# A change to a kernel

A Trainium2 kernel in raw Bass. Each change is traced through the code before it is run; then its result is given, and at the end why.

## The inputs

From the reference program:

~~~python
D_MODEL = 1024
BATCH = 1
SEQ = 256
DEPTH = 2
CHUNK = 64
N_MIXERS = 2
EPS = 1e-6
GDN_QK_HEADS = 8
GDN_V_HEADS = 16
GDN_HEAD_DIM = 128
GDN_QK_WIDTH = GDN_QK_HEADS * GDN_HEAD_DIM
GDN_V_WIDTH = GDN_V_HEADS * GDN_HEAD_DIM
GDN_CONV_CH = 2 * GDN_QK_WIDTH + GDN_V_WIDTH
GDN_IN_WIDTH = GDN_CONV_CH + GDN_V_WIDTH + 2 * GDN_V_HEADS
CONV_WIDTH = 4
FOX_HEADS = 16
FOX_HEAD_DIM = 64
FOX_WIDTH = FOX_HEADS * FOX_HEAD_DIM
FOX_IN_WIDTH = 4 * FOX_WIDTH + FOX_HEADS
Q_BLOCK = 128
N_LAYERS_A = (DEPTH + 1) // 2
N_LAYERS_B = DEPTH // 2
DEPTH_2 = 1
N_HEADS = 16
N_KV_HEADS = 2
GROUP = N_HEADS // N_KV_HEADS
HEAD_DIM = 64
WINDOW = 128
BLOCK = 128
ATTN_SCALE = 1.0 / math.sqrt(HEAD_DIM)
NEG_INF = -1e30
POOL_WINDOWS = (2, 4, 8, 16)
N_POOL_GROUPS = len(POOL_WINDOWS)
POOL_GROUP = 128
POOL_W = N_POOL_GROUPS * POOL_GROUP
Q_W = N_HEADS * HEAD_DIM
KV_W = N_KV_HEADS * HEAD_DIM
IN_W = Q_W + 2 * KV_W + POOL_W + 2 * D_MODEL
PEER_HEADS = 8
N_KEYS = 128
D_KEY = 256
def setup_inputs(seed=0):
    out = dict(first_inputs(seed))
    for name, value in second_inputs(seed + 1).items():
        if name != "x":
            out[name + "_2"] = value
    return out
def setup_inputs(seed=0):
    import zlib
    import numpy as np
    out = dict(_drawn_inputs(seed))
    spreads = {}
    factors = {'b_qn_w': 3.872, 'b_kn_w': 3.876, 'b_in_2': 2.671, 'attn_sinks_2': 6.22}
    for name, (base, spread) in spreads.items():
        noise = np.random.default_rng([zlib.crc32(name.encode()), seed]).standard_normal(out[name].shape)
        drawn = base * np.exp(spread * noise) if base else spread * noise
        out[name] = __import__('jax').numpy.asarray(drawn.astype(out[name].dtype))
    for name, factor in factors.items():
        out[name] = (out[name] * factor).astype(out[name].dtype)
    return out
~~~

## The kernel

This version passes the check below. Parts that the changes do not touch are left out, as marked.

~~~python
from contextlib import ExitStack
import concourse.bass as bass
from concourse import mybir
F32 = mybir.dt.float32
R32 = mybir.dt.float32r
B16 = mybir.dt.bfloat16
U32 = mybir.dt.uint32
ALU = mybir.AluOpType
ACT = mybir.ActivationFunctionType
AX_X = mybir.AxisListType.X
P = 128
D = 1024
KC = D // P
S = 256
# ... lines 15 to 17 left out
GQ = 8
# ... lines 19 to 41 left out
def program(nc, x, c, norm_w, ada_w, ada_b, a_w_in, a_conv_w, a_A_log, a_dt_bias, a_norm_w, a_w_out,
# ... lines 43 to 46 left out
    with ctx:
# ... lines 48 to 59 left out
        def at(off, n, tensor=AR):
            return tensor[:, off:off + n]
        RAW = [at(0, 2048, RAW01), at(2048, 2048, RAW01), at(28672, 2048), at(30720, 2048)]
        RAW = [r.rearrange("p (k n) -> p k n", k=KC) for r in RAW]
        X = at(0, 2048).rearrange("p (a n) -> p a n", a=TT)
        GATE = at(2048, 2048).rearrange("p (l n) -> p l n", l=2)
        BLK = at(4096, 8192).rearrange("p (b t) -> p b t", t=S)
        ZB = at(12288, 4096).rearrange("p (b t) -> p b t", t=S)
# ... lines 68 to 77 left out
        ones = small(128)
        ident16 = small(64).bitcast(B16)
# ... lines 80 to 82 left out
        COLS = small(238)
# ... lines 84 to 127 left out
        ada_free = sem("ada_free")
# ... lines 129 to 132 left out
        mod_T, mod_cols, mod_sum, gate_ready = (
# ... lines 134 to 142 left out
        g_sq, g_sum, g_ln, g_rn, g_norm, g_kqs, g_kk, g_k0, g_k0s, g_kks = (
            sem("g_sq"), sem("g_sum"), sem("g_ln"), sem("g_rn"), sem("g_norm"), sem("g_kqs"), sem("g_kk"), sem("g_k0"), sem("g_k0s"), sem("g_kks"))
        def pair(name):
            return [sem(f"{name}0"), sem(f"{name}1")]
        h_row, h_eg, h_dta, h_dt, h_lt, h_xt, h_xm, h_xT, h_vT, h_bv, h_kd = (
            sem("h_row"), sem("h_eg"), sem("h_dta"), sem("h_dt"), sem("h_lt"), sem("h_xt"),
            sem("h_xm"), sem("h_xT"), sem("h_vT"), sem("h_bv"), sem("h_kd"))
        h_p, h_pm, h_d, h_xx = sem("h_p"), sem("h_pm"), sem("h_d"), sem("h_xx")
        h_spread = sem("h_spread")
        h_at, h_qd = sem("h_at"), sem("h_qd")
        h_s3, h_c3, h_o, h_os, h_sq, h_oss, h_oln, h_orn, h_og, h_out = (
            sem("h_s3"), sem("h_c3"), sem("h_o"), sem("h_os"), sem("h_sq"), sem("h_oss"), sem("h_oln"),
            sem("h_orn"), sem("h_og"), sem("h_out"))
# ... lines 156 to 173 left out
        MOD_SLOT = (2, 0)
# ... lines 175 to 205 left out
        def nth(i, g, n=1, stage=0, stages=1, more=0):
            return 2 * n * stages * i + (2 * n * stage + n * (g + 1) + more)
        class Round:
            def __init__(self, at_):
                self.at, self.side = at_, at_ % 2
                self.q, self.k = BLK[:, at_, :], BLK[:, 8 + at_, :]
                self.v = [BLK[:, 16 + 2 * at_ + g, :] for g in range(2)]
                self.heads = [2 * at_, 2 * at_ + 1]
                self.sq, self.rn, self.sum = SQ[at_ == 1], RN[at_ == 1], ps[6 if at_ == 0 else 7][:, :]
            def count(self, each, more=0):
                return each * self.at + more
            def nth(self, g, n=1, stage=0, stages=1, more=0):
                return self.count(2 * n * stages, 2 * n * stage + n * (g + 1) + more)
# ... lines 219 to 231 left out
        CW, CN, CB, CP, CMX, CFF, CAN, CQN, CKN, CC = 0, 128, 144, 174, 178, 186, 194, 195, 196, 197
# ... lines 233 to 239 left out
        def bcast(ap, n):
            return ap.unsqueeze(1).broadcast_to([P, n, ap.shape[1]])
        off = [T0]
        def temp(n):
            off[0] += n
            assert off[0] <= T0 + 10496, off[0]
            return at(off[0] - n, n)
        def two(ap):
            return ap.rearrange("p (a b) -> p a b", a=2)
# ... lines 249 to 256 left out
        OS = [temp(256)]
        K0 = temp(128)
        KKs, KQs = two(temp(256)), two(temp(256))
        SQ.append(temp(512))
        DT, KKb, LT, AT, QD, BV, VN, S1h, KD, R1 = ([], [], [], [], [], [], [], [], [], [])
        for g_ in range(2):
            for lst, n in ((DT, 256), (KKb, 256), (LT, 256), (AT, 256), (QD, 128), (BV, 256), (VN, 256), (S1h, 128),
                           (KD, 128), (R1, 128)):
                lst.append(temp(n))
        LT, AT, QD, BV, KD = [LT], [AT], [QD], [BV], [KD]
        RN.append(temp(512))
        BV.append([RN[1][:, 0:256], RN[1][:, 256:512]])
        LT.append([temp(256) for g_ in range(2)])
        INVT = [ap.rearrange("p (m n) -> p m n", m=4) for ap in (temp(512), SQ[1])]
        SQo = VN
        BG3 = at(T0 + 10496, 256).bitcast(B16)
        BGR = AR[0:16, T0 + 9984:T0 + 10496]
        BGM = AR[0:16, T0 + 8192:T0 + 8448].bitcast(B16)
# ... lines 275 to 278 left out
        lvl = [LMASK[:, 16 * j + 896:16 * j + 912] for j in range(4)]
        nm1 = LMASK[:, 960:992]
        id32 = LMASK[:, 992:1024]
        XC_T = at(27648, 128).rearrange("p (m n) -> p m n", m=4)
        PC = at(27776, 128)
# ... lines 284 to 290 stand in the diff
            lst.append([temp(n) for g_ in range(2)])
        XC = temp(128).rearrange("p (m n) -> p m n", m=4)
        def left(ap, j):
            return ap.rearrange("p m (n h b) -> p m n h b", h=2, b=2 << j)[:, :, :, 0, :]
        def dense(ap, j):
            return ap.rearrange("p (m n b) -> p m n b", m=4, b=2 << j)
        A2 = [ps[0][:, 0:256], ps[1][:, 0:256]]
        B2 = [ps[0][:, 256:512], ps[1][:, 256:512]]
        ROWS = [ps[6], ps[7]]
        PA, PB, PBC = ps[2], ps[3], ps[3][:, 256:320]
        KKP, LOWC = ps[4][:, 0:256], ps[4][:, 256:384]
        KQP, K0P, MODP = ps[5][:, 0:256], ps[5][:, 256:384], ps[5][:, 384:386]
        DIAG = two(at(26880, 256))
        GATEW = [at(4096 + 2048 * u, 2048).rearrange("p (k n) -> p k n", k=KC) for u in range(4)]
        ADA_W = RAW + GATEW
# ... lines 306 to 309 left out
        aQ = two(at(aq + 1024, 512))
# ... lines 311 to 372 left out
        def _(sp):
            def load(base, i, u, w, col, rows=D):
# ... lines 375 to 380 left out
                sp.dma_start(RAW[raw_slot(base, u)][:, 0:k, :], src).then_inc(raw_in[raw_slot(base, u)], 16)
# ... lines 382 to 395 left out
            for w in (b_qn_w, b_kn_w):
                for half in range(2):
                    sp.dma_start(S2[r:r + 1, half * FD:half * FD + FD], w).then_inc(vec_in, 16)
# ... lines 399 to 446 left out
            for i in range(GQ):
# ... lines 448 to 452 left out
                sp.dma_start(RAW[slot], ada_w[1][:, TW * i:TW * i + TW].rearrange("(k p) n -> p k n", p=P)).then_inc(raw_in[slot], 16)
            for u, read, n in ((0, h_qd, GV), (2, h_vT, GV), (3, h_vT, GV), (1, h_s3, Round(GQ - 1).nth(1, 1, 2, 4))):
                if u == 1:
                    sp.wait_ge(raw_free, 8 + N_ADA + GQ - 1)
# ... lines 457 to 460 left out
            sp.wait_ge(raw_free, 8 + N_ADA + GQ)
# ... lines 462 to 482 left out
            def load_quads(u):
                sp.wait_ge(lo_ready, T_WQ + u - N_ADA - 3)
                slot = raw_slot(T_WQ, u)
                for q in range(4):
                    src = w_query[0, 256 * q:256 * q + 256, TW * u:TW * u + TW].rearrange("(k i) n -> i k n", i=32)
                    sp.dma_start(RAW[slot][32 * q:32 * q + 32, :, :], src).then_inc(raw_in[slot], 16)
# ... lines 489 to 525 left out
        def _(pool):
# ... lines 527 to 577 left out
            pool.tensor_tensor(WLO[:, 0, :, :], RAW[0], WHI[:, 0, :, :].bitcast(F32), ALU.subtract).then_inc(lo_ready, 1)
            def scores(r):
                pool.wait_ge(g_kqs, r.count(1, 1))
                if r.at >= 2:
                    pool.wait_ge(h_o, r.count(2, -2))
                for g in range(2):
                    pool.wait_ge(h_dt, r.nth(g, 2))
                    pool.tensor_tensor(two(AT[r.side][g]), KQs, two(DT[g]), ALU.mult).then_inc(h_at, 1)
                for g in range(2):
                    pool.wait_ge(h_eg, r.nth(g))
                    pool.tensor_tensor(QD[r.side][g], EG[g], r.q[:, 128:256], ALU.mult).then_inc(h_qd, 1)
            scores(Round(0))
            for i in range(GQ):
                slot = MOD_SLOT[i % 2]
                w = RAW[slot]
                pool.wait_ge(raw_in[slot], 16 * ((i + 1) // 2) + 16 * (T_AOUT // 4))
# ... lines 594 to 603 stand in the diff
            for u in range(2):
                w, done = GATEW[u], 24 + 15 * (GQ + u)
                for kk in range(KC):
                    pool.tensor_tensor(w[:, kk, :], w[:, kk, :], condT[:, kk:kk + 1].broadcast_to([P, TW]),
                                       ALU.mult).then_inc(mod_sum, 1)
                for half, more in ((4, 8), (2, 12), (1, 14)):
                    pool.wait_ge(mod_sum, done + more)
                    for kk in range(half):
                        pool.tensor_tensor(w[:, kk, :], w[:, kk, :], w[:, kk + half, :], ALU.add).then_inc(mod_sum, 1)
# ... lines 613 to 645 left out
        def _(act):
            def exp_and_ln():
                act.preload_act_table_set("natural_log_exp_and_others")
            def hi(base, i, u, k=KC):
# ... lines 650 to 652 left out
                act.activation(WHI[:, slot, 0:k, :], RAW[raw_slot(base, u)][:, 0:k, :], ACT.Copy).then_inc(hi_ready, 1)
            def product(base, i, u):
                act.wait_ge(tile_done, tile_no(base, i, u) + 2)
            def split_half(r, half, src, k=KC):
                ks = slice(half * k // 2, (half + 1) * k // 2)
                act.activation(XHI[:, ks, :], src[:, ks, :], ACT.Copy).then_inc(xhi_ready, 1)
# ... lines 659 to 662 left out
            def statistics(r, eps):
                act.wait_ge(x_ready, r + 1)
                for t in range(TT):
                    act.activation(JUNK[:, t, :], X[:, t, :], ACT.Square, accum_out=ss[:, t:t + 1]).then_inc(nt_ss, 1)
# ... lines 667 to 669 left out
                act.activation(rstd, lnss, ACT.Exp, scale=-0.5).then_inc(nt_rstd, 1)
# ... lines 671 to 694 left out
            def shifted_rows(l, vector_done, first):
# ... lines 696 to 700 left out
                def high(k):
# ... lines 702 to 705 left out
                    act.activation(XHI[:, k, :], H[:, k, :], ACT.Copy).then_inc(nt_h, 1)
# ... lines 707 to 725 left out
            act.activation(TLE, TLL, ACT.Exp, scale=-1.0).then_inc(tail_act, 1)
            act.wait_ge(tail_act, 3)
            act.activation(TLL, TLE, ACT.Ln, bias=ones[0:16, 0:1]).then_inc(tail_act, 1)
# ... lines 729 to 731 left out
            def convolve(i, n, high=True):
# ... lines 733 to 735 left out
                act.activation(CR[n % 2], bank(T_AIN, n)[:, :], ACT.Copy).then_inc(bank_free, 1)
                act.wait_ge(bank_free, 4 * i + (n + 3))
                for b in range(2):
                    act.activation(CY[n % 2][:, b, :], CR[n % 2][:, b, :], ACT.Copy,
                                   scale=COLS[:, bass.ds(8 * i + (2 * n + b + 96), 1)]).then_inc(cv_y, 1)
# ... lines 741 to 748 left out
            def squares(r):
                if r.at >= 2:
                    act.wait_ge(g_sum, r.at)
                act.activation(r.sq[:, 0:256], r.q, ACT.Square).then_inc(g_sq, 1)
                act.activation(r.sq[:, 256:512], r.k, ACT.Square).then_inc(g_sq, 1)
            def norms(r):
# ... lines 755 to 759 left out
                act.activation(r.rn, r.rn, ACT.Exp, scale=-0.5).then_inc(g_rn, 1)
            def z_tile(u, func=ACT.Silu):
                product(T_AIN + 16, 0, u)
                act.activation(ZB[:, 2 * u:2 * u + 2, :], bank(T_AIN, u)[:, :], func).then_inc(bank_free, 1)
            def late_silu():
                act.wait_ge(bank_free, 2 + T_AOUT - N_ADA)
                act.activation(ZB[:, 12:16, :], ZB[:, 12:16, :], ACT.Silu).then_inc(z_late, 1)
                exp_and_ln()
            for u in range(6):
                hi(T_AIN + 16, 0, u + 2)
                z_tile(u)
                if u == 4:
                    act.wait_ge(cv_out, 16)
                    act.wait_ge(gate_acc, KC)
                    squares(Round(0))
                    squares(Round(1))
            exp_and_ln()
            act.wait_ge(tail_dve, 15)
            act.activation(EGT, NGT[:, 1, :], ACT.Exp, scale=-1.0).then_inc(tail_act, 1)
            norms(Round(0))
            act.wait_ge(gate_acc, 2 * KC)
            norms(Round(1))
            def setup_keys(r):
                act.wait_ge(g_k0, r.count(1, 1))
                if r.at:
                    act.wait_ge(h_kd, r.count(2))
                act.activation(K0, K0P, ACT.Copy).then_inc(g_k0s, 1)
                if r.at:
                    act.wait_ge(h_at, r.count(2))
                act.activation(KQs, two(KQP), ACT.Copy).then_inc(g_kqs, 1)
            def setup_rows(r):
                if r.at:
                    act.wait_ge(h_qd, r.count(2))
                for g in range(2):
# ... lines 794 to 803 stand in the diff
                act.wait_ge(h_xx, r.count(12, 7 if part == 0 else 8))
                for q in range(rows.start, rows.stop, 32):
                    if part == 0:
                        act.activation(XPAIR[q:q + 32, :, q:q + 32], XC[q:q + 32, :, :], ACT.Copy).then_inc(h_spread, 1)
                    else:
                        act.activation(INVT[r.side][q:q + 32, :, q:q + 32], XC_T[q:q + 32, :, :], ACT.Copy).then_inc(h_spread, 1)
            def setup_v(r):
                for g in range(2):
                    act.wait_ge(h_vT, r.nth(g))
                    for cc in range(2):
                        act.activation(two(BV[r.side][g])[:, cc, :], ROWS[g][:, 256 + cc * 128:384 + cc * 128], ACT.Copy,
                                       scale=BT[:, cc, r.heads[g]:r.heads[g] + 1]).then_inc(h_bv, 1)
            def setup_kd(r):
                act.wait_ge(g_k0s, r.count(1, 1))
                for g in range(2):
                    act.wait_ge(h_dt, r.nth(g, 2))
                    act.activation(KD[r.side][g], K0, ACT.Copy, scale=two(DT[g])[:, 0, 127:128]).then_inc(h_kd, 1)
            def finish_first(r):
                for g in range(2):
                    act.wait_ge(h_s3, r.nth(g, 1, 0, 4))
                    act.activation(VN[g][:, 0:128], A2[g][:, 0:128], ACT.Copy).then_inc(h_c3, 1)
                for g in range(2):
                    act.wait_ge(h_s3, r.nth(g, 1, 1, 4))
                    act.activation(S1h[g], A2[g][:, 128:256], ACT.Copy).then_inc(h_c3, 1)
            def finish_second(r):
# ... lines 829 to 842 stand in the diff
                    act.wait_ge(h_oln, r.nth(g))
                    act.activation(RNo[g], RNo[g], ACT.Exp, scale=-0.5).then_inc(h_orn, 1)
            def inner(i, f, n):
                if f:
                    finish_first(f)
                if n:
                    setup_keys(n)
                else:
                    act.wait_ge(h_out, 2 + GQ)
                    act.wait_ge(tile_done, 24 + 2)
                    split_half(1, 0, ZB[:, 0:8, :])
                if i.at + 2 < GQ:
                    squares(Round(i.at + 2))
                if n:
                    setup_rows(n)
                if f:
                    finish_second(f)
                if n:
                    setup_decays(n)
# ... lines 862 to 872 stand in the diff
                if i.at + 2 < GQ:
                    norms(Round(i.at + 2))
                if n:
                    setup_kd(n)
                if n is None:
                    hi(T_AOUT, 0, 1)
                if i.at == GQ - 2:
                    late_silu()
            hi(T_AIN + 16, 0, 8)
            setup_keys(Round(0))
            z_tile(6, ACT.Copy)
            setup_rows(Round(0))
            setup_decays(Round(0))
            z_tile(7, ACT.Copy)
            setup_v(Round(0))
            setup_kd(Round(0))
            act.wait_ge(raw_free, 8 + N_ADA)
# ... lines 890 to 896 stand in the diff
            act.wait_ge(h_out, 2 + GV)
            act.wait_ge(half_done, 1)
            split_half(2, 0, ZB[:, 8:16, :])
            act.wait_ge(tile_done, 28 + 2)
            split_half(2, 1, ZB[:, 8:16, :])
            for u in range(4):
                hi(T_AOUT + 4, 0, u + 1)
            for h in range(2):
                cols = slice(512 * h, 512 * h + 512)
                for t in range(TT):
                    act.wait_ge(res_m, 2 * h + t + 1)
                    ins = act.activation(JUNK[:, t, cols], X[:, t, cols], ACT.Square, accum_out=SQP[:, t, h:h + 1])
# ... lines 909 to 915 left out
            act.activation(rstd, lnss, ACT.Exp, scale=-0.5).then_inc(nt_rstd, 1)
            act.wait_ge(mod_cols, 7)
            act.wait_ge(tile_done, 32 + 2)
            shifted_rows(1, ada_free, 10 + GQ)
            def evict_b(n, func=ACT.Copy):
                product(T_BIN, 0, n)
                act.activation(BLK[:, 2 * B_ORDER[n]:2 * B_ORDER[n] + 2, :], bank(T_BIN, n)[:, :], func).then_inc(bank_free, 1)
            def squares(j):
                act.activation(aSQ[:, 0:256], BLK[:, j, :], ACT.Square).then_inc(a_sq, 1)
                act.activation(aSQ[:, 256:512], BLK[:, j + 8, :], ACT.Square).then_inc(a_sq, 1)
            def norms(j):
# ... lines 927 to 929 left out
                act.activation(aRN, aRN, ACT.Exp, scale=-0.5).then_inc(a_rn, 1)
            def exponents(k):
                for g in range(2):
# ... lines 933 to 937 left out
                    if k >= 8:
                        head = 2 * (k - 8) + g
                        act.activation(ESK[:, g, :], NM[:, g, :], ACT.Exp, bias=sink[:, head:head + 1]).then_inc(a_sk, 1)
            def turned(k):
                for g in range(2):
                    act.wait_ge(a_tp, nth_pass(k, g))
                    act.activation(aPT[g], ps[3 + 2 * g][:, 0:384], ACT.Copy).then_inc(a_pt, 1)
# ... lines 945 to 952 left out
            act.activation(fE, fL, ACT.Exp, scale=-1.0).then_inc(b_g, 1)
            act.wait_ge(b_g, 2)
            act.activation(fL, fE, ACT.Ln, bias=ones[0:16, 0:1]).then_inc(b_g, 1)
# ... lines 956 to 991 left out
            def squares_two(u):
                cols = slice(TW * u, TW * u + TW)
                act.wait_ge(res_m, 5 + u)
                for t in range(TT):
                    act.activation(JUNK[:, t, cols], X[:, t, cols], ACT.Square, accum_out=SSP[:, t, u:u + 1]).then_inc(nt_ss, 1)
                act.wait_ge(nt_xn, 4 + u + 1)
                for t in range(TT):
                    act.activation(JUNKY[:, t, cols], Y[:, t, cols], ACT.Square, accum_out=SSY[:, t, u:u + 1]).then_inc(nt_ss, 1)
# ... lines 1000 to 1009 left out
            act.activation(rstd, lnss, ACT.Exp, scale=-0.5).then_inc(nt_rstd, 1)
            act.wait_ge(tile_done, 52 + 2)
            for k in range(KC):
                if k % 2 == 0:
                    act.wait_ge(nt_T, 8 + k // 2 + 1)
                act.activation(XHI[:, k, :], bo_block(k), ACT.Copy, scale=COLS[:, CMX + k:CMX + k + 1]).then_inc(nt_h, 1)
# ... lines 1016 to 1018 left out
            act.activation(RSTD1, MC[:, 0:2], ACT.Exp, scale=-0.5).then_inc(nt_rstd, 1)
# ... lines 1020 to 1026 left out
            for n in range(12):
                hi(T_CIN, 0, n + 1)
                project(n)
                if n == 1:
                    act.wait_ge(c_turn, 1)
                    act.activation(cK, ps[6][:, :], ACT.Copy).then_inc(c_k, 1)
                elif n == 9:
                    act.wait_ge(c_po, 1)
                    for j in range(4):
                        act.activation(PO[:, j, :], ps[4 + j // 2][:, (j % 2) * S:(j % 2) * S + S], ACT.Copy,
                                       scale=COLS[:, CP + j:CP + j + 1]).then_inc(c_pos, 1)
# ... lines 1038 to 1215 left out
        def _(v):
# ... lines 1217 to 1262 left out
            def weighted_sum(n, blocks):
                w, first = ADA_W[n], blocks[0]
                v.wait_ge(ada_in[n], 16)
                v.tensor_scalar(w[:, first, :], w[:, first, :], condT[:, first:first + 1], None, ALU.mult).then_inc(mod_sum, 1)
                sums[0] += 1
                for kk in blocks[1:]:
                    v.wait_ge(mod_sum, sums[0])
                    v.scalar_tensor_tensor(w[:, first, :], w[:, kk, :], condT[:, kk:kk + 1], w[:, first, :],
                                           ALU.mult, ALU.add).then_inc(mod_sum, 1)
                    sums[0] += 1
            def to_columns(n):
                v.wait_ge(raw_free, 4 + n + 1)
                if n:
                    v.wait_ge(mod_sum, sums[0])
                v.tensor_tensor(DIAG, two(ps[n % 2][:, 0:TW]), bcast(ident, 2), ALU.mult).then_inc(ada_free, 1)
                v.wait_ge(ada_free, n + 3)
                v.tensor_reduce(MC[:, 2 * n:2 * n + 2], DIAG, AX_X, ALU.add).then_inc(mod_sum, 1)
# ... lines 1280 to 1282 left out
            v.tensor_copy(COLS, ps[2][:, 0:238]).then_inc(cols_ready, 1)
# ... lines 1284 to 1294 left out
            def modulation(l, shift, scale, n):
# ... lines 1296 to 1299 left out
                v.tensor_tensor(NSC[:, l, :], NSC[:, l, :], COLS[:, CN + 8 * l:CN + 8 * l + 8], ALU.mult).then_inc(mod_cols, 1)
            v.wait_ge(mod_sum, 20)
# ... lines 1302 to 1400 left out
            v.wait_ge(tail_nbe, 1)
            v.wait_ge(tail_dve, 15)
            def normalised_q(r):
                v.wait_ge(g_rn, r.at + 1)
# ... lines 1405 to 1417 stand in the diff
            def betas(r):
                v.wait_ge(g_kks, r.count(1, 1))
                for g in range(2):
                    v.tensor_tensor(two(KKb[g]), two(ROWS[g][:, 256:512]), KKs, ALU.mult).then_inc(h_xm, 1)
            def lowers(r):
                for g in range(2):
                    v.wait_ge(h_dt, r.nth(g, 2))
                    v.wait_ge(h_xm, r.nth(g))
                    v.tensor_tensor(LT[r.side][g], KKb[g], DT[g], ALU.mult).then_inc(h_lt, 1)
            def starts(r):
                v.wait_ge(h_xT, r.count(1, 1))
                v.tensor_tensor(XC, LOWC.rearrange("p (m n) -> p m n", m=4), bcast(nm1, 4), ALU.mult).then_inc(h_xt, 1)
                v.wait_ge(h_xt, r.count(3, 1))
                v.tensor_tensor(XC, XC, bcast(id32, 4), ALU.add).then_inc(h_xt, 1)
                v.wait_ge(h_xt, r.count(3, 2))
                v.transpose(XC_T, XC).then_inc(h_xt, 1)
            def mask_level(r, j):
                v.wait_ge(h_p, r.count(6, j + 1))
                if j < 4:
                    n, b = 16 >> (j + 1), 2 << j
                    mask = lvl[j].rearrange("p (n b) -> p n b", b=b).unsqueeze(1).broadcast_to([P, 4, n, b])
                    v.tensor_tensor(dense(PC[:, 0:64], j), left(PA[:, 0:128].rearrange("p (m n) -> p m n", m=4), j),
                                    mask, ALU.mult).then_inc(h_pm, 1)
                elif j == 4:
                    v.tensor_copy(PC, PA[:, 0:128]).then_inc(h_pm, 1)
                else:
                    v.tensor_copy(XPAIR[64:128, :, :], PA[64:128, 0:256].rearrange("p (m n) -> p m n", m=4)).then_inc(h_pm, 1)
            def close_level(r, j):
                v.wait_ge(h_d, r.count(6, j + 1))
                if j < 4:
                    xx = left(XC, j)
                    v.tensor_tensor(xx, xx, dense(PBC, j), ALU.subtract).then_inc(h_xx, 1)
                    v.wait_ge(h_xx, r.count(12, 2 * j + 1))
                    v.transpose(XC_T, XC).then_inc(h_xx, 1)
                elif j == 4:
                    done = PB[:, 0:256].rearrange("p (o m n) -> p o m n", o=2, m=4)
                    v.tensor_scalar(XPAIR[32:64, :, 0:32], done[32:64, 0, :, :], -1.0, None, ALU.mult).then_inc(h_xx, 1)
                    for q in (64, 0):
                        v.tensor_scalar(INVT[r.side][q:q + 32, :, q + 32:q + 64], done[q:q + 32, 1, :, :], -1.0, None,
                                        ALU.mult).then_inc(h_xx, 1)
                else:
                    v.tensor_scalar(INVT[r.side][0:64, :, 64:128], PB[0:64, 0:256].rearrange("p (m n) -> p m n", m=4), -1.0, None,
                                    ALU.mult).then_inc(h_xx, 1)
            def remainder(r):
                for g in range(2):
                    v.wait_ge(h_s3, r.nth(g, 1, 2, 4))
# ... lines 1464 to 1478 stand in the diff
            def inner(i, f, n):
                ahead = n if f else None
                mask_level(i, 0)
# ... lines 1482 to 1490 stand in the diff
                if n:
                    keys(n)
# ... lines 1493 to 1518 stand in the diff
            v.sem_inc(h_out, 2)
            v.wait_ge(bias_in, 32)
            v.wait_ge(raw_free, 8 + N_ADA)
            gates(0, (ps[4], ps[5]))
            for r in (Round(0), Round(1)):
                normalised_q(r)
# ... lines 1525 to 1531 stand in the diff
            v.memset(INVT[0], 0.0)
            starts(Round(0))
            v.wait_ge(g_norm, 4)
            v.memset(INVT[1], 0.0)
# ... lines 1536 to 1542 stand in the diff
            modulation(1, MC[:, 0:8], MC[:, 8:16], 4)
            for u in range(1, 4):
                lo(T_AOUT, 0, u + 1)
            split_x(2, ZB[:, 8:16, :])
            for u in range(3):
# ... lines 1548 to 1563 left out
            shifted_rows(1, ada_free)
            lo(T_BIN, 0, 1)
            lo(T_BIN, 0, 2)
            v.wait_ge(raw_free, 8 + N_ADA + GQ + 4)
# ... lines 1568 to 1582 left out
            for cc in range(2):
                v.tensor_tensor_scan(NCB[0:16, cc * 128:cc * 128 + 128], ones[0:16, :], fL[:, cc * 128:cc * 128 + 128],
                                     0.0 if cc == 0 else NCB[0:16, 127:128], ALU.mult, ALU.add).then_inc(b_y, 1)
                v.wait_ge(b_y, 4 + cc)
# ... lines 1587 to 1602 left out
            def values(j):
                v.wait_ge(a_vt, j + 1)
                for g in range(2):
                    v.tensor_copy(aVP[:, :, g, 64 * g:64 * g + 64], two(ps[7][:, 0:256])[:, :, 64 * g:64 * g + 64]).then_inc(a_vp, 1)
# ... lines 1607 to 1629 left out
            def split_low(r, half, to, src):
                v.wait_ge(xhi_ready, 2 * r + half + 1)
# ... lines 1632 to 1634 left out
            def gated(k):
                v.wait_ge(a_o, k + 1)
                zb = BLK[:, k + 24, :]
                v.tensor_tensor(zb, ps[6][:, 0:256], zb, ALU.mult).then_inc(a_out, 1)
# ... lines 1639 to 1656 left out
            for u in range(4):
# ... lines 1658 to 1668 left out
                v.tensor_tensor(Y[:, :, cols], X[:, :, cols], bcast(FNW[:, cols], 2), ALU.mult).then_inc(nt_xn, 1)
# ... lines 1670 to 1969 left out
        def _(pe):
# ... lines 1971 to 2025 left out
            def modulation(n, blocks):
                pe.wait_ge(ada_in[n], 16)
                pe.wait_ge(ada_free, n + 1)
# ... lines 2029 to 2031 left out
            def summed_modulation(n, first, done):
                pe.wait_ge(mod_sum, done)
                pe.wait_ge(ada_free, n + 1)
# ... lines 2035 to 2054 left out
            pe.wait_ge(ada_free, 10)
            pe.wait_ge(mod_sum, 24)
            pe.wait_ge(nt_h, KC)
            mm(ps[5][:, 0:16], ones[0:1, :], rowf, start=True, stop=True).then_inc(mod_T, 1)
# ... lines 2059 to 2078 left out
            def norm_sums(r):
# ... lines 2080 to 2082 left out
                mm(r.sum, ones, r.sq, start=True, stop=True).then_inc(g_sum, 1)
            norm_sums(Round(0))
            norm_sums(Round(1))
            for u in range(2):
                pe.wait_ge(gate_acc, KC * (u + 1))
                mm(ps[4 + u].rearrange("p (t n) -> p t n", t=2), ones, GSUM[:, u, :, :], start=True, stop=True).then_inc(raw_free, 2)
            columns_tile(T_AIN, 0, 22)
            def setup_rows(r):
# ... lines 2091 to 2095 left out
                for g in range(2):
                    h = r.heads[g]
                    mm(ROWS[g][:, :], SELB[:, h:h + 1].broadcast_to([P, P]), BG3, start=True, stop=True).then_inc(h_row, 1)
            def setup_keys(r):
                pe.wait_ge(g_norm, r.count(2, 2))
                pe.wait_ge(ada_free, r.count(1, 9))
                if r.at == 0:
                    pe.wait_ge(g_ln, 2)
                for cc in range(2):
                    kc = r.k[:, cc * 128:cc * 128 + 128]
                    ins = mm(KKP[:, cc * 128:cc * 128 + 128], kc, kc, start=True, stop=True)
                ins.then_inc(g_kk, 1)
                for cc in range(2):
# ... lines 2109 to 2118 stand in the diff
            def diagonal_blocks():
                return [(m, q, m // 2, 128 * (m % 2) + q) for m in range(4) for q in (0, 32, 64, 96)]
            def setup_low(r):
                pe.wait_ge(h_lt, r.nth(1))
                for m, q, g, at_ in diagonal_blocks():
                    ins = mm(LOWC[q:q + 32, 32 * m:32 * m + 32], LT[r.side][g][q:q + 32, at_:at_ + 32], ident[q:q + 32, q:q + 32],
                             start=True, stop=True)
                ins.then_inc(h_xT, 1)
            def modulator(r):
# ... lines 2128 to 2134 stand in the diff
                    mm(bank_[:, :], ident16, BG3, start=True, stop=True)
            def level_p(r, j, spare=0):
                lt = LT[r.side]
                keep_wide(PA, spare)
                if j == 0:
                    pe.wait_ge(h_xt, r.count(3, 2))
                elif j < 5:
                    pe.wait_ge(h_xx, r.count(12, 2 * j - 1))
                else:
                    pe.wait_ge(h_xx, r.count(12, 9))
                    pe.wait_ge(h_spread, r.count(6, 2))
                if j < 4:
                    for m, q, g, at_ in diagonal_blocks():
                        ins = mm(PA[q:q + 32, 32 * m:32 * m + 32], lt[g][q:q + 32, at_:at_ + 32], XC[q:q + 32, m, :],
                                 start=True, stop=True)
                elif j == 4:
                    for m, q, g, at_ in diagonal_blocks():
                        if q % 64 == 0:
                            ins = mm(PA[q + 32:q + 64, 32 * m:32 * m + 32], lt[g][q:q + 32, at_ + 32:at_ + 64], XC[q:q + 32, m, :],
                                     start=True, stop=True)
                else:
                    for m in range(4):
                        at_ = 128 * (m % 2)
                        ins = mm(PA[64:128, 64 * m:64 * m + 64], lt[m // 2][0:64, at_ + 64:at_ + 128], XPAIR[0:64, m, :],
                                 start=True, stop=True)
                ins.then_inc(h_p, 1)
            def level_d(r, j, spare=0):
                if j == 0 and r.at:
                    pe.wait_ge(h_xx, r.count(12))
                keep_wide(PB, spare)
                pe.wait_ge(h_pm, r.count(6, j + 1))
                if j == 0:
                    pe.wait_ge(h_xt, r.count(3, 3))
                elif j < 5:
                    pe.wait_ge(h_xx, r.count(12, 2 * j))
                else:
                    pe.wait_ge(h_xx, r.count(12, 11))
                    pe.wait_ge(h_spread, r.count(6, 4))
                if j < 4:
                    for m, q, g, at_ in diagonal_blocks():
                        ins = mm(PBC[q:q + 32, 16 * m:16 * m + 16], XC_T[q:q + 32, m, :], PC[q:q + 32, 16 * m:16 * m + 16],
                                 start=True, stop=True)
                elif j == 4:
                    for m in range(4):
                        pm = PC[:, 32 * m:32 * m + 32]
                        mm(PB[32:64, 32 * m:32 * m + 32], XC_T[32:64, m, :], pm[32:64, :], start=True, stop=True)
                        for q in (0, 64):
                            ins = mm(PB[q:q + 32, 128 + 32 * m:160 + 32 * m], pm[q + 32:q + 64, :], XC_T[q + 32:q + 64, m, :],
                                     start=True, stop=True)
                else:
                    for m in range(4):
                        ins = mm(PB[0:64, 64 * m:64 * m + 64], XPAIR[64:128, m, :], INVT[r.side][64:128, m, 64:128],
                                 start=True, stop=True)
                ins.then_inc(h_d, 1)
            def finish(r, step):
                for g in range(2):
                    if step == 0:
                        pe.wait_ge(h_xx, r.count(12, 12))
                        pe.wait_ge(h_spread, r.count(6, 6))
                        pe.wait_ge(h_bv, r.nth(g, 2))
                        if r.at:
                            pe.wait_ge(h_orn, Round(r.at - 1).nth(g))
                        mm(A2[g][:, 0:128], INVT[r.side][:, 2 * g, :], BV[r.side][g][:, 0:128], start=True, stop=True).then_inc(h_s3, 1)
                    elif step == 1:
                        pe.wait_ge(h_c3, r.nth(g, 1, 0, 3))
                        pe.wait_ge(h_kd, r.nth(g))
                        mm(A2[g][:, 128:256], KD[r.side][g], VN[g][:, 0:128], start=True, stop=True).then_inc(h_s3, 1)
                    elif step == 2:
# ... lines 2203 to 2209 stand in the diff
                        pe.wait_ge(h_qd, r.nth(g))
                        pe.wait_ge(h_at, r.nth(g))
                        mm(A2[g][:, 0:128], VN[g][:, 0:128], AT[r.side][g][:, 0:128], start=True, stop=True)
                        mm(A2[g][:, 128:256], S1h[g], QD[r.side][g], start=True, stop=False)
# ... lines 2214 to 2219 stand in the diff
                level_d(i, 0, 2)
                if f:
                    finish(f, 0)
# ... lines 2223 to 2240 stand in the diff
                if n:
                    setup_values(n)
                level_p(i, 4, 0 if n else 2)
                level_d(i, 4, 1)
                if f:
# ... lines 2246 to 2255 stand in the diff
            pe.wait_ge(tail_dve, 15)
            pe.wait_ge(tail_nbe, 1)
# ... lines 2258 to 2263 stand in the diff
            pe.wait_ge(bank_free, 2 + T_AOUT - N_ADA)
            rounds(inner)
            def out_products(u, kh, order):
                slot = w_slot(T_AOUT + 4 * kh, u)
                for t, kk in order:
                    o = ps[2 + 2 * t + u // 2][:, (u % 2) * TW:(u % 2) * TW + TW]
                    for n, (xx, w) in enumerate(((XHI, WHI), (XLO, WHI), (XHI, WLO))):
                        ins = mm(o, xx[:, kk, t * P:t * P + P], w[:, slot, kk, :],
                                 start=(kh == 0 and u % 2 == 0 and kk == 0 and n == 0),
                                 stop=(kh == 1 and kk == KC - 1 and n == 2), skip_group_check=True)
# ... lines 2274 to 2276 left out
            pe.wait_ge(h_orn, 2 * (GQ - 1))
            finish(Round(GQ - 1), 0)
            pe.wait_ge(lo_ready, tile_no(T_AOUT, 0, 0))
            pe.wait_ge(x_split, 4)
            for step in range(1, 6):
                ins = out_products(0, 0, by_token[3 * step - 3:3 * step if step < 5 else 16])
# ... lines 2283 to 2290 stand in the diff
                    out_products(u, 0, by_half[0]).then_inc(half_done, 1)
                    out_products(u, 0, by_half[1]).then_inc(tile_done, 1)
            for u in range(4):
                pe.wait_ge(lo_ready, tile_no(T_AOUT + 4, 0, u))
                if u == 0:
# ... lines 2296 to 2301 left out
            def summed_gate(u):
                pe.wait_ge(mod_sum, 24 + 15 * (GQ + u + 1))
                mm(ps[6 + u // 2][:, (u % 2) * TW:(u % 2) * TW + TW], ones, GATEW[u][:, 0, :],
# ... lines 2305 to 2312 left out
            def forget_rows():
                pe.wait_ge(nt_h, 2 * KC)
                pe.wait_ge(ada_free, 10 + GQ + 4)
# ... lines 2316 to 2473 left out
            def keep_residual(t, h):
                mm(ps[4 + 2 * t + h][:, :], ident, X[:, t, 512 * h:512 * h + 512], start=True, stop=False,
                   skip_group_check=True)
# ... lines 2477 to 2599 left out
~~~

## The check

Each version is built for the chip and then run in the instruction-level simulator with its race detector on. The run must end, and the outputs must be finite and agree with the reference within bounds. A version can fail by a data race, a semaphore race, a deadlock, NaN or inf, wrong values, a read of memory that it has not written, or a refusal by the build. The simulator fills memory that was never written with NaN and refuses most reads of bytes that still belong to an earlier tile. The race detector takes semaphore waits and drains, with what follows from them, as order. Queue order serves between TensorE's matmuls and transposes, except in the row-tile case below; on another engine it does not order a compute instruction's write after an earlier compute instruction's read, whatever the distance. It also counts as data races, when nothing orders them, two engines on one PSUM bank and 32-partition quadrant, reads included; two matmuls from different row tiles of one tiling mode into one bank and quadrant; and two Pool instructions in which different Q7 cores both read or both write the same 16 partitions, the cores being counted from each operand's start partition. A wait on an engine's compute instruction covers its earlier compute instructions. Most reads of SBUF or PSUM bytes last written under another tensor's name are refused, padding included.

## Change 1, to the kernel above

~~~diff
--- before.py
+++ after.py
@@ -284,7 +284,8 @@
         XPAIR = at(27904, 256).rearrange("p (m n) -> p m n", m=4)
         OS.append(temp(256))
         RNo = [temp(256)]
-        negu = temp(128)
+        negu = temp(64).bitcast(B16)
+        temp(64)
         strict = temp(128)
         RNo.append(temp(256))
         for lst, n in ((AT, 256), (QD, 128), (KD, 128)):
@@ -594,10 +595,10 @@
                 for kk in range(KC):
                     pool.tensor_tensor(w[:, kk, :], w[:, kk, :], condT[:, kk:kk + 1].broadcast_to([P, TW]),
                                        ALU.mult).then_inc(mod_sum, 1)
-                for half, done in ((4, 8), (2, 12), (1, 14)):
+                for half, done in ((4, 8), (2, 12)):
                     pool.wait_ge(mod_sum, 15 * i + (24 + done))
                     for kk in range(half):
-                        pool.tensor_tensor(w[:, kk, :], w[:, kk, :], w[:, kk + half, :], ALU.add).then_inc(mod_sum, 1)
+                        pool.tensor_tensor(w[:, kk, :], w[:, kk, :], w[:, kk + half, :], ALU.add).then_inc(mod_sum, half if half == 2 and kk else 1)
                 if i + 1 < GQ:
                     scores(Round(i + 1))
             pool.wait_ge(gate_in, 32 + 64)
@@ -794,10 +795,14 @@
                     act.wait_ge(h_row, r.nth(g))
                     act.activation(EG[g], ROWS[g][:, 128:256], ACT.Exp).then_inc(h_eg, 1)
             def setup_decays(r):
+                if r.at:
+                    act.wait_ge(h_kd, r.count(2))
+                    act.wait_ge(h_at, r.count(2))
+                    act.wait_ge(h_lt, r.count(2))
                 for g in range(2):
                     act.wait_ge(h_dta, r.nth(g))
                     for cc in range(2):
-                        act.activation(two(DT[g])[:, cc, :], two(DT[g])[:, cc, :], ACT.Exp,
+                        act.activation(two(DT[g])[:, cc, :], ROWS[g][:, cc * 128:cc * 128 + 128], ACT.Exp,
                                        bias=NGT[:, cc, r.heads[g]:r.heads[g] + 1]).then_inc(h_dt, 1)
             def spread(r, part):
                 rows = (slice(0, 64), slice(64, 128), slice(0, 64))[part]
@@ -829,14 +834,13 @@
                 for g in range(2):
                     act.wait_ge(h_s3, r.nth(g, 1, 3, 4))
                     act.activation(VN[g][:, 128:256], B2[g][:, 128:256], ACT.Copy).then_inc(h_c3, 1)
-            def finish_out(r):
+            def finish_squares(r):
+                for g in range(2):
+                    act.wait_ge(h_o, r.nth(g))
+                    act.activation(SQo[g], A2[g], ACT.Square).then_inc(h_sq, 1)
+            def finish_norms(r):
                 if r.at:
                     act.wait_ge(h_out, r.count(2, 2))
-                for g in range(2):
-                    act.wait_ge(h_o, r.nth(g))
-                    act.activation(OS[g], A2[g], ACT.Copy).then_inc(h_os, 1)
-                    act.activation(SQo[g], A2[g], ACT.Square).then_inc(h_sq, 1)
-            def finish_norms(r):
                 for g in range(2):
                     act.wait_ge(h_oss, r.nth(g))
                     act.activation(RNo[g], B2[g], ACT.Ln, scale=1.0 / P, bias=eps6).then_inc(h_oln, 1)
@@ -862,11 +866,11 @@
                 else:
                     split_half(1, 1, ZB[:, 0:8, :])
                 if f:
-                    finish_out(f)
+                    finish_squares(f)
+                if n:
+                    setup_v(n)
                 spread(i, 0)
                 spread(i, 1)
-                if n:
-                    setup_v(n)
                 spread(i, 2)
                 if f:
                     finish_norms(f)
@@ -890,7 +894,7 @@
             rounds(inner)
             finish_first(Round(GQ - 1))
             finish_second(Round(GQ - 1))
-            finish_out(Round(GQ - 1))
+            finish_squares(Round(GQ - 1))
             finish_norms(Round(GQ - 1))
             for u in range(1, 4):
                 hi(T_AOUT, 0, u + 1)
@@ -1405,13 +1409,6 @@
                 v.scalar_tensor_tensor(r.q, r.q, P ** -0.5, r.rn[:, 0:256], ALU.mult, ALU.mult).then_inc(g_norm, 1)
             def normalised_k(r):
                 v.tensor_tensor(r.k, r.k, r.rn[:, 256:512], ALU.mult).then_inc(g_norm, 1)
-            def decays(r):
-                if r.at:
-                    v.wait_ge(h_kd, r.count(2))
-                    v.wait_ge(h_at, r.count(2))
-                for g in range(2):
-                    v.wait_ge(h_eg, r.nth(g))
-                    v.tensor_tensor(two(DT[g]), two(ROWS[g][:, 0:256]), bcast(negu, 2), ALU.add).then_inc(h_dta, 1)
             def keys(r):
                 v.wait_ge(g_kk, r.count(1, 1))
                 v.tensor_tensor(KKs, two(KKP), bcast(strict, 2), ALU.mult).then_inc(g_kks, 1)
@@ -1464,15 +1461,18 @@
                     v.wait_ge(h_bv, r.nth(g, 2))
                     v.scalar_tensor_tensor(R1[g], B2[g][:, 0:128], NBE[:, r.heads[g]:r.heads[g] + 1],
                                            BV[r.side][g][:, 128:256], ALU.mult, ALU.add).then_inc(h_og, 1)
-            def normed(r, g):
+            def gated(r):
                 if r.at >= 6:
                     v.wait_ge(z_late, 1)
+                for g in range(2):
+                    v.wait_ge(h_sq, r.nth(g))
+                    zb = ZB[:, r.heads[g], :]
+                    v.scalar_tensor_tensor(zb, A2[g], COLS[:, CAN:CAN + 1], zb, ALU.mult, ALU.mult).then_inc(h_os, 1)
+            def normed(r, g):
                 v.wait_ge(h_orn, r.nth(g))
                 v.wait_ge(h_os, r.nth(g))
-                v.scalar_tensor_tensor(OS[g], OS[g], COLS[:, CAN:CAN + 1], RNo[g], ALU.mult, ALU.mult).then_inc(h_og, 1)
-                v.wait_ge(h_og, r.nth(g, 1, 1, 2))
                 zb = ZB[:, r.heads[g], :]
-                v.tensor_tensor(zb, OS[g], zb, ALU.mult).then_inc(h_out, 1)
+                v.tensor_tensor(zb, zb, RNo[g], ALU.mult).then_inc(h_out, 1)
             def modulator(r):
                 v.wait_ge(raw_free, r.count(1, 8 + N_ADA + 1))
                 v.tensor_scalar(MC[:, 2 * r.at:2 * r.at + 2], MODP, 1.0, None, ALU.mult).then_inc(ada_free, 1)
@@ -1482,9 +1482,9 @@
                 if ahead:
                     normalised_q(ahead)
                 close_level(i, 0)
+                mask_level(i, 1)
                 if ahead:
                     normalised_k(ahead)
-                mask_level(i, 1)
                 if f and f.at:
                     normed(Round(f.at - 1), 1)
                 close_level(i, 1)
@@ -1493,26 +1493,27 @@
                 mask_level(i, 2)
                 if f:
                     remainder(f)
-                close_level(i, 2)
                 if n:
-                    decays(n)
+                    betas(n)
                 else:
                     split_x_half(1, 0, ZB[:, 0:8, :])
+                close_level(i, 2)
                 mask_level(i, 3)
-                if n:
-                    betas(n)
-                close_level(i, 3)
-                mask_level(i, 4)
                 if n:
                     lowers(n)
                 else:
                     split_x_half(1, 1, ZB[:, 0:8, :])
+                close_level(i, 3)
+                if f:
+                    modulator(f)
+                mask_level(i, 4)
+                if f:
+                    gated(f)
                 close_level(i, 4)
                 if n:
                     v.wait_ge(h_spread, i.count(6, 6))
                     starts(n)
                 mask_level(i, 5)
-                modulator(i)
                 if f:
                     normed(f, 0)
                 close_level(i, 5)
@@ -1525,7 +1526,6 @@
                 normalised_k(r)
             keys(Round(0))
             lo(T_AIN + 16, 0, 8)
-            decays(Round(0))
             betas(Round(0))
             lowers(Round(0))
             v.memset(XPAIR[0:32, :, 32:64], 0.0)
@@ -1536,7 +1536,9 @@
             rounds(inner)
             lo(T_AOUT, 0, 1)
             normed(Round(GQ - 2), 1)
+            modulator(Round(GQ - 1))
             remainder(Round(GQ - 1))
+            gated(Round(GQ - 1))
             for g in range(2):
                 normed(Round(GQ - 1), g)
             v.wait_ge(ada_free, 10 + GQ)
@@ -2109,10 +2111,16 @@
                     chunk = slice(cc * 128, cc * 128 + 128)
                     mm(KQP[:, cc * 128:cc * 128 + 128], r.k[:, chunk], r.q[:, chunk], start=True, stop=True)
                 pe.transpose(K0P, r.k[:, 0:128], ident).then_inc(g_k0, 1)
-            def setup_values(r):
+            def setup_masks(r):
                 for g in range(2):
                     pe.wait_ge(h_eg, r.nth(g))
                     pe.wait_ge(h_xm, r.nth(g))
+                    for cc in range(2):
+                        ins = mm(ROWS[g][:, cc * 128:cc * 128 + 128], ident16, negu, start=False, stop=True, skip_group_check=True)
+                    ins.then_inc(h_dta, 1)
+            def setup_values(r):
+                for g in range(2):
+                    pe.wait_ge(h_dt, r.nth(g, 2))
                     for cc in range(2):
                         ins = pe.transpose(ROWS[g][:, 256 + cc * 128:384 + cc * 128], r.v[g][:, cc * 128:cc * 128 + 128], ident)
                     ins.then_inc(h_vT, 1)
@@ -2128,7 +2136,9 @@
                 pe.wait_ge(mod_sum, r.count(15, 24 + 15))
                 pe.wait_ge(ada_free, r.count(1, 10))
                 for cc in range(2):
-                    ins = mm(MODP[:, cc:cc + 1], RAW[MOD_SLOT[r.side]][:, 0, cc * 128:cc * 128 + 128], ones[:, 0:1], start=True, stop=True)
+                    for half in range(2):
+                        ins = mm(MODP[:, cc:cc + 1], RAW[MOD_SLOT[r.side]][:, half, cc * 128:cc * 128 + 128], ones[:, 0:1],
+                                 start=(half == 0), stop=(half == 1))
                 ins.then_inc(raw_free, 1)
             def keep_wide(bank_, n):
                 for _ in range(n):
@@ -2203,7 +2213,7 @@
                         pe.wait_ge(h_c3, r.nth(g, 1, 1, 3))
                         mm(B2[g][:, 0:128], r.k[:, 128:256], S1h[g], start=True, stop=True).then_inc(h_s3, 1)
                     elif step == 3:
-                        pe.wait_ge(h_og, r.nth(g, 1, 0, 2))
+                        pe.wait_ge(h_og, r.nth(g))
                         mm(B2[g][:, 128:256], INVT[r.side][:, 2 * g + 1, :], R1[g], start=True, stop=True).then_inc(h_s3, 1)
                     elif step == 4:
                         pe.wait_ge(h_c3, r.nth(g, 1, 2, 3))
@@ -2214,6 +2224,7 @@
                         mm(A2[g][:, 128:256], VN[g][:, 128:256], AT[r.side][g][:, 128:256], start=False, stop=True).then_inc(h_o, 1)
                     else:
                         pe.wait_ge(h_sq, r.nth(g))
+                        pe.wait_ge(h_os, r.nth(g))
                         mm(B2[g], ones, SQo[g], start=True, stop=True).then_inc(h_oss, 1)
             def inner(i, f, n):
                 level_p(i, 0)
@@ -2223,18 +2234,21 @@
                 level_p(i, 1, 0 if f else 2)
                 if f:
                     finish(f, 1)
+                    modulator(f)
+                level_d(i, 1, 0 if f else 2)
                 if n:
                     setup_keys(n)
-                level_d(i, 1, 0 if n else 1)
+                level_p(i, 2, 0 if n else 1)
                 if f:
                     finish(f, 2)
-                level_p(i, 2, 0 if f else 2)
                 if n:
                     setup_rows(n)
-                level_d(i, 2, 0 if n else 2)
+                level_d(i, 2, 0 if n else 1)
                 if f:
                     finish(f, 3)
-                level_p(i, 3, 0 if f else 2)
+                if n:
+                    setup_masks(n)
+                level_p(i, 3)
                 if f:
                     finish(f, 4)
                 level_d(i, 3, 0 if f else 2)
@@ -2246,10 +2260,9 @@
                     finish(f, 5)
                 if n:
                     setup_low(n)
-                level_p(i, 5, 0 if f else 2)
-                modulator(i)
                 if i.at + 2 < GQ:
                     norm_sums(Round(i.at + 2))
+                level_p(i, 5, 0 if f else 2)
                 level_d(i, 5)
             setup_keys(Round(0))
             columns_half(T_AIN, 0, 23, 0)
@@ -2258,6 +2271,7 @@
             setup_rows(Round(0))
             columns_half(T_AIN, 0, 23, 1)
             pe.wait_ge(cv_out, 16)
+            setup_masks(Round(0))
             setup_values(Round(0))
             setup_low(Round(0))
             pe.wait_ge(gate_ready, 2)
@@ -2283,8 +2297,12 @@
                 if step == 5:
                     ins.then_inc(tile_done, 1)
                 finish(Round(GQ - 1), step)
+                if step == 1:
+                    modulator(Round(GQ - 1))
             for u in range(1, 4):
                 pe.wait_ge(lo_ready, tile_no(T_AOUT, 0, u))
+                if u == 2:
+                    pe.wait_ge(ada_free, 10 + GQ)
                 if u < 3:
                     out_products(u, 0, by_token).then_inc(tile_done, 1)
                 else:
~~~

### Trace

1. Hunks in order.
 - Layout: `negu` becomes `temp(64).bitcast(B16)` plus a 64-column pad, so later offsets are unchanged.
 - Pool: the third level (1, 14) of the modulation sum goes, and the last add of the second level increments `mod_sum` by 2.
 - ACT `setup_decays`: new waits on `h_kd`, `h_at` and `h_lt`; Exp reads `ROWS[g]` instead of `DT[g]`.
 - ACT `finish_out` becomes `finish_squares`. The copy to `OS` is gone, `h_out` moves to `finish_norms`, and `setup_v` goes before the spreads.
 - DVE: `decays` is removed with its waits; `gated` is new; `normed` is shorter; `inner` is reordered; `modulator(i)` becomes `modulator(f)` after `close_level(i, 3)`; the prologue and tail follow suit.
 - PE: new `setup_masks`; `setup_values` waits on `h_dt`; `modulator` accumulates two halves; step 3 waits on a new `h_og` count; step 5 also waits on `h_os`; `inner` is reordered, with `modulator(f)` before `setup_keys(n)`.

2. `mod_sum` arithmetic. One round gives 8 multiplies, 4 adds, then kk=0 with 1 and kk=1 with 2: 8+4+1+2 = 15. Round 0 ends at 24+15 = 39, and PE waits `r.count(15, 24 + 15)` = 39. Round 7 ends at 24+120 = 144, which equals `done` = 24+15*8 for the first GATEW tile. An increment of 2 is not new: `then_inc(raw_free, 2)` stands in the passing code. This closes.

3. PE `modulator`: does the second `start=True` wipe the first column? For cc=0, half 0 starts and half 1 adds; for cc=1, the start clears bits of bank 5 but not data. The Trainium skill's PSUM page says only bits are cleared, and column 0 is already complete. Slots 0 and 1 of RAW hold the two partial sums, w0+w2 and w1+w3 after level 4, so the total is right. This closes.

4. `setup_masks`: `mm(ROWS[g][...], ident16, negu, start=False)` adds onto columns 0 to 255. `setup_rows` wrote all 512 columns of that bank with start, so their bits are set and the mask is added. The operands are both bf16. Who writes `negu` is in left-out lines; the writer uses the name, and nothing printed contradicts it. It waits on `h_eg`, so EG has read columns 128 to 255 unmasked, and on `h_xm`, so `betas` has finished with the bank. PE's side closes.

5. Removed `decays` carried waits: `h_kd`, `h_at` (moved to ACT) and `v.wait_ge(h_eg, r.nth(g))`. The last ordered DVE after ACT's Exp, which itself waits on `h_row`, which PE posts on the `ROWS` matmul. Who now orders `betas` after `ROWS` is written? The whole of it is:
 `v.wait_ge(g_kks, r.count(1, 1))`, then `v.tensor_tensor(two(KKb[g]), two(ROWS[g][:, 256:512]), KKs, ALU.mult)`.
 `g_kks` is posted by DVE's own `keys(r)`, which waits on `g_kk` from PE `setup_keys(r)`. PE issues `setup_rows(r)` after `setup_keys(r)`, so `g_kk` says nothing of it.

6. Round 0 by hand. PE: `setup_keys(Round(0))`, `columns_half(..., 23, 0)`, `setup_rows(Round(0))`, `columns_half(..., 23, 1)`, `setup_masks`. DVE: `keys(Round(0))`, `lo(T_AIN + 16, 0, 8)`, `betas(Round(0))`. The body of `lo` is left out, so a wait inside it might conceivably cover round 0. Its ACT counterpart `hi(T_AIN + 16, 0, 8)` stands ahead of `setup_rows(Round(0))` on ACT, so that one cannot.

7. Round 1 settles it without `lo`. In inner(0), f is None and n = Round(1). DVE runs `keys(1)`, `mask_level(0, 2)`, `betas(1)`. `mask_level(0, 2)` waits `h_p` ≥ 3, posted by PE `level_p(0, 2)`. On PE the order is `level_p(i, 2)`, then `setup_rows(n)`. So the latest PE event DVE has seen comes before `setup_rows(1)`.
 `ROWS[0]` is `ps[6]`, and PE writes all 512 columns of it while DVE reads columns 256 to 511. Neither waits for the other: `setup_masks` waits on `h_xm`, but only after `setup_rows`. DVE can read round 0's transposed values, and the same bank and quadrants are touched by two engines. ACT's Exp on `ROWS[g][:, 128:256]` is likewise unordered with this DVE read. This is a data race on every schedule.

8. Bank 5 and `ada_free`. PE inner 1 (f = 0, n = 2) runs `modulator(0)`, `level_d(1, 1)`, then `setup_keys(2)`, which waits `r.count(1, 9)` = 11. Before any modulator the count is 10 (`pe.wait_ge(ada_free, 10)`, and 10+GQ after all eight). Only DVE `modulator(0)` makes it 11.

9. On DVE, inner 1 puts `keys(2)` first, then `modulator(f)` after `close_level(i, 3)`. `keys(2)` waits `g_kk` ≥ 3, posted inside `setup_keys(2)`. PE waits for DVE and DVE for PE: a cycle. Formerly `modulator(0)` ran at the end of inner 0, so 11 was there. This is a second certain fault, but in inner 1, after the unordered read of step 7.

10. Remaining places.
 - `gated` waits on `h_sq`, so ACT's square of A2 precedes DVE's read. The next A2 write is ordered by step 0's `h_orn`, which descends from step 5's wait on `h_os`.
 - `h_og` now counts one per head, matching `r.nth(g)` in step 3.
 - `finish_norms` reads B2 after `h_oss`. ACT `setup_decays` reads `ROWS` after `h_dta`, and `setup_values` waits on `h_dt` before writing the bank again.
 - `DT` is guarded by `h_kd`, `h_at` and `h_lt`.
 These close.

11. Weighing. The arithmetic and the mask accumulation hold. Two faults are certain: `betas` lost its order behind `setup_rows` and the Exp when `decays` left, and `setup_keys(n)` waits on a `modulator(f)` that DVE reaches only after `keys(n)`. The race is met in inner 0 at the latest, possibly already in the prologue. The hang comes one round later. The forecast is a data race on the `ROWS` banks; a hang would be the report only if races were told after the run.

Verdict before the run: it fails with a data race (chance of passing: 3 in 100).

### Result

The version failed with a data race.

~~~text
PsumBankConflict: PSUM bank conflict (core 0): PE WRITE(ps6) and the earlier DVE READ(ps6) both use PSUM bank 6, partitions 0-31, and nothing orders them: the earlier instruction is DVE instruction #213 and engine PE is only synchronized with DVE instructions through #211.
Prior Instruction I-4085 : DVE TensorTensor wait:S[g_kks]>=1 out=[dt.float32@arena_set+19328:[[32768, 128], [1, 256]]] in=[dt.float32@ps6_set+256:[[512, 128], [1, 256]], dt.float32@arena_set+18048:[[32768, 128], [1, 256]]] op=AluOpType.mult  update:S[h_xm]++1
Current Instruction I-7582 :  PE Matmult wait:S[g_k0s]>=1 out=[dt.float32@ps6_set:[[512, 128], [1, 512]]] in=[dt.bfloat16@arena_set+53760:[[65536, 128], [1, 512]], dt.bfloat16@small_set+2428:[[5248, 128], [0, 128]]] start_tensor_calc=True stop_tensor_calc=True tile_size=(128, 128) tile_position=(0, 0)  update:S[h_row]++1
~~~

## Trying a fix

Step 7 names it: `h_xm` DVE read I-4085 of `ps6` waits only `g_kks`, while PE's `h_row` matmul I-7582 follows unordered. `betas` needs `h_eg`, covering PE and ACT. Step 9's `ada_free` cycle also needs DVE `modulator(f)` before `keys(n)`, after `close_level(i, 1)`.

~~~diff
--- before.py
+++ after.py
@@ -1416,4 +1416,5 @@
                 v.wait_ge(g_kks, r.count(1, 1))
                 for g in range(2):
+                    v.wait_ge(h_eg, r.nth(g))
                     v.tensor_tensor(two(KKb[g]), two(ROWS[g][:, 256:512]), KKs, ALU.mult).then_inc(h_xm, 1)
             def lowers(r):
@@ -1489,4 +1490,6 @@
                     normed(Round(f.at - 1), 1)
                 close_level(i, 1)
+                if f:
+                    modulator(f)
                 if n:
                     keys(n)
@@ -1505,6 +1508,4 @@
                     split_x_half(1, 1, ZB[:, 0:8, :])
                 close_level(i, 3)
-                if f:
-                    modulator(f)
                 mask_level(i, 4)
                 if f:
~~~

`h_eg` follows both the PE write and ACT's read of each bank, and neither waits for `betas(n)`. PE issues `modulator(f)` before `level_d(i, 1)`, so the moved DVE read finds its input and raises `ada_free` before `keys(n)`. Every count stays the same, and the tail is untouched. The remaining risk is a further fault behind these, in the hidden waits of `setup_rows` and `norm_sums` or the hidden writer of `negu`. Chance of passing: 79 in 100.

The patched version passed the check.

The run bears out the two repairs together; neither was tested alone, and the deadlock was never seen in a run. The patched version was not run on a chip. The pair in the message is round 0's, as `S[g_kks]>=1` shows, which is the case of step 6; step 7 traces the same fault in round 1. The patch cures both faults. The wait on `h_eg` keeps `betas(n)` from overlapping ACT's Exp, which one bank requires. The move gives up the change's place for DVE `modulator(f)` after `close_level(i, 3)`.

## Why change 1 failed

The rule is the check's: two engines on one PSUM bank and quadrant need an order, reads included. Before change 1, `decays(r)` stood ahead of `betas(r)` on DVE and held `v.wait_ge(h_eg, r.nth(g))`, which protected the later read as well.

The second rule is that an engine must not wait for a count that another raises only after a wait for something that the first engine posts after its own wait. Before change 1, `modulator(i)` raised `ada_free` at the end of each round.

A chip would be harmed: `betas` can multiply by stale contents, and the Trainium skill's PSUM page says concurrent accesses to a bank and quadrant raise `PSUM_COLLISION`.

The trace in hindsight. The forecast was right. Step 5 decided it, with step 7 for the later rounds.

Step 3 is false in "Slots 0 and 1 of RAW hold the two partial sums": they are blocks 0 and 1 of the one slot `RAW[MOD_SLOT[r.side]]`, where `MOD_SLOT = (2, 0)`. The sum is still right.

Step 6 left round 0 open on the unprinted body of `lo`; the message settles that no wait there helped.

The deadlock of steps 8 and 9 recounts: `setup_keys(Round(2))` needs `ada_free` ≥ 2+9 = 11, while DVE blocks in `keys` before `modulator(f)`. The patched version does not have it, since `modulator(f)` now precedes `keys(n)`.

To carry over. When a block is deleted because its arithmetic moves to another engine, list its waits and check whether later instructions on the old engine relied on them for order against another engine's accesses, reads of a shared PSUM bank included. When an increment moves later, check that no engine waits for it while the raising engine still needs something from that waiting engine.
